# A change to a kernel

A Trainium2 kernel in Tile for eight cores. Each change is traced through the code before it is run; then its result is given, and at the end why.

## The inputs

From the reference program:

~~~python
D_MODEL = 2048
BATCH = 1
SEQ = 256
DEPTH = 1
MEM_LEN = 256
CONV_WIDTH = 1024
CONV_K = 31
SSM_WIDTH = 1024
SSM_GROUP = 16
SSM_GROUPS = SSM_WIDTH // SSM_GROUP
SSM_STATE = 64
XA_HEADS = 4
XA_HEAD_DIM = D_MODEL // XA_HEADS
D_FF = 5632
FFN_K = 3
EPS = 1e-6
DT_MIN = 1e-3
DT_MAX = 1e-1
IN_COLS = 2 * CONV_WIDTH + SSM_WIDTH + 2 * D_MODEL
kernel_name = "griffin_gated_conformer_s5_hybrid"
~~~

The reference program's inputs, by name, type and shape, before any split over the cores:

~~~text
x: bfloat16 [1, 256, 2048]
mem: bfloat16 [1, 256, 2048]
mix_norm_g: bfloat16 [1, 2048]
w_in: bfloat16 [1, 2048, 7168]
conv_dw_w: bfloat16 [1, 31, 1024]
conv_dw_b: bfloat16 [1, 1024]
conv_ln_g: bfloat16 [1, 1024]
conv_ln_b: bfloat16 [1, 1024]
conv_w_pw: bfloat16 [1, 1024, 2048]
ssm_a_re: bfloat16 [1, 64, 64]
ssm_a_im: bfloat16 [1, 64, 64]
ssm_log_dt: bfloat16 [1, 64]
ssm_b_re: bfloat16 [1, 64, 64, 16]
ssm_b_im: bfloat16 [1, 64, 64, 16]
ssm_c_re: bfloat16 [1, 64, 16, 64]
ssm_c_im: bfloat16 [1, 64, 16, 64]
ssm_d: bfloat16 [1, 1024]
ssm_w_glu: bfloat16 [1, 1024, 4096]
w_out: bfloat16 [1, 2048, 2048]
xa_norm_g: bfloat16 [1, 2048]
mem_norm_g: bfloat16 [1, 2048]
xa_w_q: bfloat16 [1, 2048, 2048]
xa_w_kv: bfloat16 [1, 2048, 4096]
xa_w_o: bfloat16 [1, 2048, 2048]
ffn_norm_g: bfloat16 [1, 2048]
ffn_w_up: bfloat16 [1, 2048, 11264]
ffn_dw_w: bfloat16 [1, 3, 11264]
ffn_w_down: bfloat16 [1, 5632, 2048]
final_norm_g: bfloat16 [2048]
~~~

## The kernel

This version passes the check below.

~~~python
import math
from concourse import mybir
import concourse.bass as bass
from concourse.masks import make_identity
BF = mybir.dt.bfloat16
F = mybir.dt.float32
H = mybir.dt.float16
A = mybir.AluOpType
ACT = mybir.ActivationFunctionType
X = mybir.AxisListType.X
AX = ("core_a", "core_b", "hbm")
G = [list(range(8))]
EPS = 1e-6
MAGIC = 12582912.0
TWO_PI = 6.2831845
S5 = 86016
GW = 123648
HC = 135936
def input_shard_spec():
    return {
        "mem": (None, None, AX),
        "xa_norm_g": (None, AX),
        "mem_norm_g": (None, AX),
        "ffn_norm_g": (None, AX),
        "conv_dw_w": (None, None, AX),
        "conv_dw_b": (None, AX),
        "conv_ln_g": (None, AX),
        "conv_ln_b": (None, AX),
        "conv_w_pw": (None, None, AX),
        "ssm_a_re": (None, AX, None),
        "ssm_a_im": (None, AX, None),
        "ssm_log_dt": (None, AX),
        "ssm_b_re": (None, AX, None, None),
        "ssm_b_im": (None, AX, None, None),
        "ssm_c_re": (None, AX, None, None),
        "ssm_c_im": (None, AX, None, None),
        "ssm_d": (None, AX),
        "w_out": (None, None, AX),
        "xa_w_q": (None, AX, None),
        "xa_w_o": (None, None, AX),
        "ffn_w_down": (None, AX, None),
    }
def kernel(tc, ins, outs):
    nc = tc.nc
    V, S, T, P, SY = nc.vector, nc.scalar, nc.tensor, nc.gpsimd, nc.sync
    sync_dep = mybir.DependencyInfo(mybir.DependencyClass.Sync, mybir.DependencyReason.DATA)
    pid = SY.partition_id()
    pidv = V.partition_id()
    with (
        tc.sbuf_pool(name="sb", bufs=1) as pool,
        tc.sbuf_pool(name="ov", bufs=1) as ov,
        tc.psum_pool(name="ps", bufs=8) as pp,
        tc.manual_schedule(),
    ):
        def sb(shape, dt, name):
            return pool.tile(shape, dt, name=name)
        def ob(shape, dt, name, off):
            return ov.tile(shape, dt, name=name, offset=off)
        def bank(name, dt=F):
            n = 512 if dt == F else 1024
            return pp.tile([128, n], dt, name=name, tag="bank")
        chain = []
        def wload(out, in_, depth=2, after=None):
            d = SY.dma_start(out=out, in_=in_)
            if after is not None:
                tc.add_manual_dep(d.ins, after.ins.name, sync_dep, reason="leave the queue to an exchange")
            if len(chain) >= depth:
                tc.add_manual_dep(d.ins, chain[-depth].ins.name, sync_dep, reason="pace weights")
            chain.append(d)
            return d
        def wloads(tile, src, parts=2, depth=2):
            n = tile.shape[1] // parts
            for i in range(parts):
                wload(tile[:, i * n : (i + 1) * n], src[:, i * n : (i + 1) * n], depth)
        cur = [None, None, 0]
        def opencc(outs_, stream):
            closecc()
            g = tc.collective(replica_groups=G, shared_outs=outs_, sems=len(outs_), stream=stream)
            cur[:] = [g, g.__enter__(), 0]
        def closecc():
            if cur[0] is not None:
                cur[0].__exit__(None, None, None)
                cur[0] = None
        def send(dst, src, **kw):
            cc = cur[1]
            r = cc.sems[cur[2]]
            cur[2] += 1
            inc = cc.remote_dma_broadcast_einops(dst, src, remote_sem=r, **kw)
            cc.wait_inc(r, inc, acquire=[dst])
        xs = ob([128, 2, 2048], BF, "xs", 77824)
        xv = ins["x"][0].rearrange("(a p) d -> p a d", p=128)
        vecg = sb([16, 128], BF, "vecg")
        vecs = sb([39, 128], BF, "vecs")
        ldt = sb([4, 2], BF, "ldt")
        Bn = sb([128, 2, 4, 16], BF, "Bn")
        Cn = sb([128, 2, 64], BF, "Cn")
        xo = sb([128, 2, 256], BF, "xo")
        ms = sb([128, 2, 256], BF, "ms")
        onb = sb([128, 1], BF, "onb")
        V.memset(onb[:], 1.0)
        dmy = sb([128, 1], F, "dmy")
        SY.dma_start(out=xs[:, :, 0:512], in_=xv[:, :, 0:512])
        S.dma_start(out=vecg[:], in_=ins["mix_norm_g"][0].rearrange("(r c) -> r c", c=128))
        SY.dma_start(out=xs[:, :, 512:1024], in_=xv[:, :, 512:1024])
        S.activation(dmy[:], onb[:], ACT.Exp)
        S.dma_start(out=ldt[:], in_=ins["ssm_log_dt"][0].rearrange("(j g) -> j g", g=2))
        SY.dma_start(out=xs[:, :, 1024:1536], in_=xv[:, :, 1024:1536])
        S.dma_start(out=vecs[0:4, :], in_=ins["ssm_a_re"][0].rearrange("(j g) p -> j (g p)", g=2))
        SY.dma_start(out=xs[:, :, 1536:2048], in_=xv[:, :, 1536:2048])
        S.dma_start(out=vecs[4:8, :], in_=ins["ssm_a_im"][0].rearrange("(j g) p -> j (g p)", g=2))
        wv = ins["w_in"][0].rearrange("(k p) c -> p k c", p=128)
        win = ob([128, 16, 896], BF, "win", 0)
        w_ssm, w_ca, w_cb, w_ga, w_gb = (win[:, :, 0:128], win[:, :, 128:256], win[:, :, 256:384], win[:, :, 384:640], win[:, :, 640:896])
        wloads(w_ssm, wv[:, :, bass.ds(2048 + pid * 128, 128)], 2, 3)
        S.dma_start(out=vecs[8:39, :], in_=ins["conv_dw_w"][0])
        for i, nm in enumerate(("ssm_b_re", "ssm_b_im")):
            S.dma_start(out=Bn[:, i], in_=ins[nm][0].rearrange("(j g) p h -> (g p) j h", g=2))
        XAG, MEG, FFG, DWB, SSD, LNG, LNB = 0, 2, 4, 6, 7, 8, 9
        wloads(w_ga, wv[:, :, bass.ds(3072 + pid * 256, 256)], 2, 3)
        for i, nm in enumerate(("ssm_c_re", "ssm_c_im")):
            SY.dma_start(out=Cn[:, i], in_=ins[nm][0].rearrange("g h p -> (g h) p"))
        SY.dma_start(out=xo[:], in_=xv[:, :, bass.ds(pid * 256, 256)])
        SY.dma_start(out=ms[:], in_=ins["mem"][0].rearrange("(a p) d -> p a d", p=128))
        wloads(w_cb, wv[:, :, bass.ds(1024 + pid * 128, 128)], 2, 3)
        wloads(w_ca, wv[:, :, bass.ds(pid * 128, 128)], 2, 3)
        wloads(w_gb, wv[:, :, bass.ds(5120 + pid * 256, 256)], 2, 3)
        kvv = ins["xa_w_kv"][0].rearrange("(k p) c -> p k c", p=128)
        wkv = ob([128, 16, 512], BF, "wkv", 28672)
        wloads(wkv[:, :, 0:256], kvv[:, :, bass.ds(pid * 256, 256)])
        gv = ins["ssm_w_glu"][0].rearrange("(k p) c -> p k c", p=128)
        wpw = ob([128, 8, 256], BF, "wpw", GW)
        wgl = ob([128, 8, 512], BF, "wgl", GW + 4096)
        wload(wgl[:, :, 256:512], gv[:, :, bass.ds(2048 + pid * 256, 256)])
        wload(wgl[:, :, 0:256], gv[:, :, bass.ds(pid * 256, 256)])
        wload(wpw[:], ins["conv_w_pw"][0].rearrange("(k p) c -> p k c", p=128))
        wq = sb([128, 2, 2048], BF, "wq")
        wloads(wq, ins["xa_w_q"][0].rearrange("(k p) c -> p k c", p=128))
        idf = sb([128, 128], F, "idf")
        make_identity(nc, idf[:])
        nhalf = sb([128, 2], F, "nhalf")
        P.memset(nhalf[:], -0.5)
        tix = ob([128, 256], F, "tix", HC + 4096)
        P.iota(tix[:], pattern=[[1, 256]], base=0, channel_multiplier=0, allow_small_or_imprecise_dtypes=True)
        bd = ob([128, 2, 640], BF, "bd", S5 + 12288)
        P.memset(bd[:], 0.0)
        vecp = sb([10, 128], BF, "vecp")
        r0 = 0
        for nm, n in (("xa_norm_g", 2), ("mem_norm_g", 2), ("ffn_norm_g", 2), ("conv_dw_b", 1), ("ssm_d", 1), ("conv_ln_g", 1), ("conv_ln_b", 1)):
            P.dma_start(out=vecp[r0 : r0 + n, :], in_=ins[nm][0].rearrange("(r c) -> r c", c=128))
            r0 += n
        epst = sb([128, 1], F, "epst")
        V.memset(epst[:], EPS)
        onh = sb([128, 1], H, "onh")
        V.memset(onh[:], 1.0)
        hp = sb([128, 30 + 256], H, "hp")
        V.memset(hp[:, 0:30], 0.0)
        ubs = [sb([128, 258], BF, f"ub{i}") for i in range(3)]
        for u in ubs:
            V.memset(u[:, 0:2], 0.0)
        idb = sb([128, 128], BF, "idb")
        V.tensor_copy(idb[:], idf[:])
        idh = sb([128, 128], H, "idh")
        V.tensor_copy(idh[:], idf[:])
        mask8 = sb([128, 8], BF, "mask8")
        mg2 = sb([128, 2], BF, "mg2")
        with nc.allow_low_precision("0/1 mask"):
            V.tensor_reduce(mask8[:], idf[:].rearrange("p (g h) -> p g h", h=16), X, A.add)
            V.tensor_reduce(mg2[:], idf[:].rearrange("p (g h) -> p g h", h=64), X, A.add)
        sel8 = sb([8, 8, 16], BF, "sel8")
        V.tensor_copy(sel8[:], idf[0:8, 0:8].unsqueeze(2).to_broadcast([8, 8, 16]))
        idg = sb([128, 16], F, "idg")
        V.tensor_reduce(idg[:], idf[:].rearrange("k (q p) -> k p q", q=8), X, A.add)
        tokm = sb([128, 8, 16], F, "tokm")
        V.tensor_scalar(tokm[:], idg[:].unsqueeze(1).to_broadcast([128, 8, 16]), 1.0 / 2048, None, A.mult)
        def rsqrt_cols(dst, src, scale):
            V.tensor_scalar(dst, src, scale, EPS, A.mult, A.add)
            return P.tensor_tensor(dst, dst, nhalf[0 : dst.shape[0], 0 : dst.shape[1]], A.pow)
        def bcast_cols(col, name, eng=None, split=1):
            ps = bank("bc_" + name)
            if split == 1:
                hl_ = sb([128, 1, 2], H, "hl_" + name)
                V.tensor_copy(hl_[:, 0], col)
            elif split:
                hl_ = sb([128, 2, 2], BF, "hl_" + name)
                V.tensor_copy(hl_[:, 0], col)
                V.tensor_tensor(hl_[:, 1], col, hl_[:, 0], A.subtract)
            for a in range(2):
                for n in range(split or 1):
                    w = hl_[:, n, a : a + 1] if split else col[:, a : a + 1]
                    T.matmul(ps[:, a * 128 : (a + 1) * 128], w.to_broadcast([128, 128]), (idf, idh, idb)[split][:], start=n == 0, stop=n == (split or 1) - 1)
            t = sb([128, 256], F, "rb_" + name)
            (S.copy if eng is None or eng is S else eng.tensor_copy)(t[:], ps[:, 0:256])
            return t
        def vec_T(src, n, name, copy=True):
            ps = bank("pv_" + name, BF)
            T.transpose(ps[:, 0:n], src[:, :], idb[0:n, 0:n])
            t = sb([128, n], F, "vT_" + name)
            if not copy:
                return t, ps
            V.tensor_copy(t[:], ps[:, 0:n])
            return t
        def proj(w, src, col, ps, ks=range(16)):
            for k in ks:
                T.matmul(ps, w[:, k, col : col + 128], src[:, k // 2, k % 2, :], start=k == 0, stop=k == 15)
        vG = vec_T(vecg, 16, "g")
        xall = ob([128, 8, 2, 256], H, "xall", 69632)
        xsq = sb([128, 8], F, "xsq")
        sc = sb([128, 20, 4], F, "sc")
        dt_, ar, u1, mg, phi, cs, sn, t1, t2, nr, ni, den, zr, zi, k1, fr, k2, t3, t4, mdt = (sc[:, i] for i in range(20))
        def x_chunk(q):
            ptx = bank(f"ptx{q}", BF)
            pv = ptx[:].rearrange("p (k t) -> p k t", k=4)
            for k in range(4):
                for a in range(2):
                    T.transpose(pv[:, k, a * 128 : (a + 1) * 128], xs[:, a, (q * 4 + k) * 128 : (q * 4 + k + 1) * 128], idb[:])
            for k in range(4):
                kc = q * 4 + k
                V.tensor_scalar(xall[:, kc // 2, kc % 2], pv[:, k], vG[:, kc : kc + 1], None, A.mult)
        def x_sq(q2):
            for a in range(2):
                jk = ob([128, 1024], BF, "jk", HC + a * 2048)
                S.activation(jk[:], xs[:, a, q2 * 1024 : (q2 + 1) * 1024], ACT.Square, accum_out=xsq[:, a * 2 + q2 : a * 2 + q2 + 1])
        ldb = sb([4, 128], BF, "ldb")
        dw2 = sb([128, 31], BF, "dw2")
        xcol = sb([128, 2], F, "xcol")
        dgw = ob([128, 31, 128], BF, "dgw", S5 + 29696)
        def dgw_part(k0, k1_):
            P.tensor_tensor(dgw[:, k0:k1_], idb[:].unsqueeze(1).to_broadcast([128, k1_ - k0, 128]), dw2[:, k0:k1_].unsqueeze(2).to_broadcast([128, k1_ - k0, 128]), A.mult)
        def frac(out, u, tmp):
            V.tensor_scalar(tmp, u, MAGIC, MAGIC, A.add, A.subtract)
            V.tensor_tensor(out, u, tmp, A.subtract)
        for g in range(2):
            V.tensor_copy(ldb[:, g * 64 : (g + 1) * 64], ldt[:, g : g + 1].to_broadcast([4, 64]))
        x_chunk(0)
        x_chunk(1)
        x_sq(0)
        pld = bank("pld", BF)
        T.transpose(pld[:, 0:4], ldb[:, :], idb[0:4, 0:4])
        S.activation(dt_, pld[:, 0:4], ACT.Exp)
        vS, pvs = vec_T(vecs, 39, "s", False)
        ai = vS[:, 4:8]
        x_chunk(2)
        x_chunk(3)
        x_sq(1)
        us = sb([128, 256], H, "us")
        pu = bank("pu")
        proj(w_ssm, xall, 0, pu[:, 0:256])
        V.reduce_sum(xcol[:], xsq[:, 0:4].rearrange("p (a q) -> p a q", a=2), axis=X)
        rsqrt_cols(xcol[:], xcol[:], 1.0 / 2048)
        V.tensor_copy(vS[:], pvs[:, 0:39])
        V.tensor_scalar(dw2[:], vS[:, 8:39], 0.5, None, A.mult)
        V.tensor_scalar(ar, vS[:, 0:4], -1e-4, None, A.min)
        V.tensor_tensor(mdt, dt_, ar, A.mult)
        V.tensor_tensor(u1, dt_, ai, A.mult)
        S.activation(mg, mdt, ACT.Exp)
        for i in range(2):
            for g in range(2):
                V.tensor_tensor(bd[:, i].rearrange("p (j x) -> p j x", x=160)[:, :, g * 16 : g * 16 + 16], Bn[:, i], mg2[:, g : g + 1].unsqueeze(2).to_broadcast([128, 4, 16]), A.mult)
        for k0 in range(0, 31, 8):
            dgw_part(k0, min(31, k0 + 8))
        cd = ob([128, 2, 8, 64], BF, "cd", HC)
        for i in range(2):
            P.tensor_tensor(cd[:, i], Cn[:, i].unsqueeze(1).to_broadcast([128, 8, 64]), mask8[:].unsqueeze(2).to_broadcast([128, 8, 64]), A.mult)
        pwb = bank("pwb", BF)
        for i in range(2):
            for j in range(4):
                T.transpose(pwb[:, (i * 4 + j) * 128 : (i * 4 + j + 1) * 128], bd[:, i, j * 128 : (j + 1) * 128], idb[:])
        WB = ob([128, 8, 128], BF, "WB", S5 + 24576)
        S.activation(WB[:].rearrange("p a b -> p (a b)"), pwb[:], ACT.Copy)
        S.activation(dmy[:], nhalf[:, 0:1], ACT.Sin)
        V.tensor_scalar(u1, u1, 1.0 / (2 * math.pi), None, A.mult)
        frac(phi, u1, k1)
        rx_ = bcast_cols(xcol[:], "x", V, 0)
        V.tensor_tensor(us[:], pu[:, 0:256], rx_[:], A.mult)
        pvp = bank("pv_p", BF)
        T.transpose(pvp[:, 0:10], vecp[:, :], idb[0:10, 0:10])
        vP = sb([128, 10], F, "vT_p")
        S.copy(vP[:], pvp[:, 0:10])
        ang = ob([128, 4, 256], F, "ang", S5 + 18432)
        kk = ob([128, 4, 256], F, "kk", HC + 5120)
        tc_ = ob([128, 4, 256], BF, "tc_", S5)
        ts_ = ob([128, 4, 256], BF, "ts_", S5 + 2048)
        hs = ob([128, 4, 256], H, "hs", HC + 12288)
        def table(jp):
            js = slice(2 * jp, 2 * jp + 2)
            for j in (2 * jp, 2 * jp + 1):
                V.tensor_scalar(ang[:, j], tix[:], phi[:, j : j + 1], None, A.mult)
            V.tensor_scalar(kk[:, js], ang[:, js], MAGIC, MAGIC, A.add, A.subtract)
            V.tensor_tensor(kk[:, js], ang[:, js], kk[:, js], A.subtract)
        def table_act(jp):
            js = slice(2 * jp, 2 * jp + 2)
            S.activation(hs[:, js], kk[:, js], ACT.Sin, scale=TWO_PI / 2)
            S.activation(hs[:, js], hs[:, js], ACT.Square, scale=math.sqrt(2.0))
            S.activation(ts_[:, js], kk[:, js], ACT.Sin, scale=TWO_PI)
        pgs = [bank(f"pg{i}") for i in range(2)]
        def gate_mm(i, w, c, ks=range(16)):
            proj(w, xall, c * 128, pgs[i][:, c * 256 : (c + 1) * 256], ks)
        gate_mm(0, w_ga, 0, range(8))
        pbs = [bank(f"pb{n}") for n in range(4)]
        for jp in range(2):
            for i in range(2):
                for j in range(2):
                    T.matmul(pbs[jp * 2 + i][:, j * 256 : (j + 1) * 256], WB[:, i * 4 + jp * 2 + j, :], us[:], start=True, stop=True)
        gate_mm(0, w_ga, 0, range(8, 16))
        gate_mm(0, w_ga, 1)
        table(0)
        table_act(0)
        table(1)
        bu = ob([128, 2, 4, 256], BF, "bu", S5 + 4096)
        zin = ob([128, 2, 4, 256], BF, "zin", S5 + 8192)
        zz = ob([128, 2, 4, 256], BF, "zz", S5 + 12288)
        tm = ob([128, 4, 4, 256], BF, "tm", S5 + 16384)
        for i in range(2):
            (S.copy if i == 0 else V.tensor_copy)(bu[:, i, 0:2].rearrange("p j t -> p (j t)"), pbs[i][:])
        table_act(1)
        V.tensor_scalar(tc_[:, 0:2], hs[:, 0:2], -1.0, 1.0, A.mult, A.add)
        V.tensor_scalar(t3, phi, 0.25, None, A.add)
        frac(fr, t3, k2)
        S.activation(sn, phi, ACT.Sin, scale=TWO_PI)
        S.activation(cs, fr, ACT.Sin, scale=TWO_PI)
        def s5_in(jp):
            js = slice(2 * jp, 2 * jp + 2)
            V.tensor_tensor(tm[:, 0, js], bu[:, 0, js], tc_[:, js], A.mult)
            V.tensor_tensor(tm[:, 3, js], bu[:, 0, js], ts_[:, js], A.mult)
            V.tensor_tensor(tm[:, 1, js], bu[:, 1, js], ts_[:, js], A.mult)
            V.tensor_tensor(tm[:, 2, js], bu[:, 1, js], tc_[:, js], A.mult)
            V.tensor_tensor(zin[:, 0, js], tm[:, 0, js], tm[:, 1, js], A.add)
            V.tensor_tensor(zin[:, 1, js], tm[:, 2, js], tm[:, 3, js], A.subtract)
        def s5_scan(j):
            for i in range(2):
                V.tensor_tensor_scan(zz[:, i, j], mg[:, j : j + 1].to_broadcast([128, 256]), zin[:, i, j], 0.0, A.mult, A.add)
        def s5_out(jp):
            js = slice(2 * jp, 2 * jp + 2)
            V.tensor_tensor(tm[:, 0, js], zz[:, 0, js], tc_[:, js], A.mult)
            V.tensor_tensor(tm[:, 1, js], zz[:, 1, js], ts_[:, js], A.mult)
            V.tensor_tensor(tm[:, 2, js], zz[:, 0, js], ts_[:, js], A.mult)
            V.tensor_tensor(tm[:, 3, js], zz[:, 1, js], tc_[:, js], A.mult)
        pt = bank("pt_m", BF)
        ptv = pt[:, 0:512].rearrange("p (c t) -> p c t", c=2)
        for c in range(2):
            for a in range(2):
                T.transpose(ptv[:, c, a * 128 : (a + 1) * 128], ms[:, a, c * 128 : (c + 1) * 128], idb[:])
        pcb = bank("pcb")
        proj(w_cb, xall, 0, pcb[:, 0:256])
        for i in range(2):
            S.copy(bu[:, i, 2:4].rearrange("p j t -> p (j t)"), pbs[2 + i][:])
        S.activation(dmy[:], onb[:], ACT.Tanh)
        s5_in(0)
        cb = sb([128, 256], F, "cb")
        V.tensor_tensor(cb[:], pcb[:, 0:256], rx_[:], A.mult)
        S.activation(cb[:], cb[:], ACT.Tanh, scale=0.5)
        pca = bank("pca")
        proj(w_ca, xall, 0, pca[:, 0:256])
        pwc = bank("pwc", BF)
        cdv = cd[:].rearrange("p i g s -> p i (g s)")
        for i in range(2):
            for j in range(4):
                T.transpose(pwc[:, (i * 4 + j) * 128 : (i * 4 + j + 1) * 128], cdv[:, i, j * 128 : (j + 1) * 128], idb[:])
        gate_mm(1, w_gb, 0, range(8))
        xg = sb([128, 2, 256], H, "xg_m")
        for c in range(2):
            S.activation(xg[:, c], ptv[:, c], ACT.Copy, scale=vP[:, MEG + c : MEG + c + 1])
        sq = sb([128, 2, 256], BF, "sqt_m")
        S.activation(sq[:], ptv, ACT.Square)
        P.tensor_tensor(t1, ar, ar, A.mult)
        P.tensor_tensor(t2, ai, ai, A.mult)
        P.tensor_tensor(den, t1, t2, A.add)
        V.reciprocal(den, den)
        P.tensor_tensor(ni, mg, sn, A.mult)
        P.tensor_tensor(nr, mg, cs, A.mult)
        P.tensor_scalar(nr, nr, -1.0, None, A.add)
        P.tensor_tensor(t1, nr, ar, A.mult)
        P.tensor_tensor(t2, ni, ai, A.mult)
        P.tensor_tensor(t3, ni, ar, A.mult)
        P.tensor_tensor(t4, nr, ai, A.mult)
        P.tensor_tensor(zr, t1, t2, A.add)
        P.tensor_tensor(zi, t3, t4, A.subtract)
        P.tensor_tensor(zr, zr, den, A.mult)
        P.tensor_tensor(zi, zi, den, A.mult)
        P.tensor_scalar(t1, zr, -1.0, None, A.mult)
        P.tensor_scalar(t2, zi, -1.0, None, A.mult)
        mall = ob([128, 8, 2, 256], H, "all_m", 77824)
        es_m = sb([128, 8, 2], F, "es_m")
        opencc([es_m[:], mall[:]], "a")
        s5_scan(0)
        ca = sb([128, 256], F, "ca")
        V.tensor_tensor(ca[:], pca[:, 0:256], rx_[:], A.mult)
        V.scalar_tensor_tensor(hp[:, 30:286], cb[:], 1.0, ca[:], A.add, A.mult)
        s5_scan(1)
        V.tensor_scalar(tc_[:, 2:4], hs[:, 2:4], -1.0, 1.0, A.mult, A.add)
        s5_in(1)
        pcv = bank("pcv")
        def conv(k0, k1_):
            for k in range(k0, k1_):
                T.matmul(pcv[:, 0:256], dgw[:, k], hp[:, k : k + 256], start=k == 0, stop=k == 30, skip_group_check=True)
        conv(0, 5)
        psm = bank("sq_m")
        for a in range(2):
            for c in range(2):
                T.matmul(psm[:, a : a + 1], sq[:, c, a * 128 : (a + 1) * 128], onb[:], start=c == 0, stop=c == 1)
        conv(5, 31)
        gate_mm(1, w_gb, 0, range(8, 16))
        st = sb([128, 2], F, "st_m")
        WC = ob([128, 8, 128], BF, "WC", S5 + 26624)
        wct = ob([128, 4, 4, 128], BF, "wct", HC + 10240)
        for n, (i, z) in enumerate(((0, zr), (1, zi), (0, t2), (1, t1))):
            if n == 0:
                S.activation(st[:], psm[:, 0:2], ACT.Copy)
            for j in range(4):
                S.activation(wct[:, n, j], pwc[:, (i * 4 + j) * 128 : (i * 4 + j + 1) * 128], ACT.Copy, scale=z[:, j : j + 1])
        send(es_m[:], st[:], repeat="R p f -> S p R f")
        send(mall[:], xg[:], repeat="R p c f -> S p R c f")
        hes = sb([128, 8, 4], F, "hes")
        yall = ob([128, 8, 256], H, "yall", HC + 4096)
        hl = ob([128, 8, 256], H, "hl", HC)
        KA = ob([128, 8, 2, 256], H, "KA", 45056)
        opencc([hes[:], yall[:], hl[:], KA[:]], "b")
        P.tensor_tensor(WC[:, 0:4], wct[:, 0], wct[:, 1], A.subtract)
        P.tensor_tensor(WC[:, 4:8], wct[:, 2], wct[:, 3], A.add)
        dgd = sb([128, 128], BF, "dgd")
        V.tensor_scalar(dgd[:], idb[:], vP[:, SSD : SSD + 1], None, A.mult)
        s5_scan(2)
        hc = sb([128, 256], H, "hc")
        V.tensor_scalar(hc[:], pcv[:, 0:256], vP[:, DWB : DWB + 1], None, A.add)
        hsq = sb([128, 256], BF, "hsq")
        S.activation(hsq[:], hc[:], ACT.Square)
        s5_scan(3)
        colm = sb([128, 2], F, "colm")
        V.reduce_sum(colm[:], es_m[:].rearrange("p r f -> p f r"), axis=X)
        rsqrt_cols(colm[:], colm[:], 1.0 / 2048)
        s5_out(0)
        s5_out(1)
        V.tensor_tensor(tm[:, 0], tm[:, 0], tm[:, 1], A.subtract)
        V.tensor_tensor(tm[:, 2], tm[:, 2], tm[:, 3], A.add)
        kvT = sb([128, 2, 2, 256], H, "kvT")
        def kv_mm(i, c, pk=None, ks=range(16)):
            pk = bank(f"pk{i}{c}") if pk is None else pk
            proj(wkv, mall, i * 256 + c * 128, pk[:, 0:256], ks)
            return pk
        pxo = bank("pxo", BF)
        pxv = pxo[:, 0:512].rearrange("p (c t) -> p c t", c=2)
        for c in range(2):
            for a in range(2):
                T.transpose(pxv[:, c, a * 128 : (a + 1) * 128], xo[:, a, c * 128 : (c + 1) * 128], idb[:])
        phs = bank("phs")
        for a in range(2):
            T.matmul(phs[:, a : a + 1], hc[:, a * 128 : (a + 1) * 128], onh[:], start=True, stop=True)
            T.matmul(phs[:, 2 + a : 3 + a], hsq[:, a * 128 : (a + 1) * 128], onb[:], start=True, stop=True)
        hst = sb([128, 4], F, "hst")
        S.activation(hst[:], phs[:, 0:4], ACT.Copy, scale=1.0 / 1024)
        send(hes[:], hst[:], repeat="R p f -> S p R f")
        gate_mm(1, w_gb, 1)
        pk00 = kv_mm(0, 0)
        py = bank("py")
        T.matmul(py[:, 0:256], dgd[:], us[:], start=True, stop=False)
        for j in range(4):
            for q, w in ((0, 0), (2, 4)):
                T.matmul(py[:, 0:256], WC[:, w + j, :], tm[:, q, j], start=False, stop=(j == 3 and q == 2))
        y = sb([128, 256], H, "y")
        S.activation(y[:], py[:, 0:256], ACT.Gelu_apprx_tanh)
        S.activation(dmy[:], onb[:], ACT.Silu)
        lc = sb([128, 8], F, "lc")
        hm = sb([128, 4], F, "hm")
        V.reduce_sum(hm[:], hes[:].rearrange("p r f -> p f r"), axis=X)
        V.tensor_tensor(lc[:, 4:6], hm[:, 0:2], hm[:, 0:2], A.mult)
        V.tensor_tensor(lc[:, 2:4], hm[:, 2:4], lc[:, 4:6], A.subtract)
        V.tensor_scalar(lc[:, 2:4], lc[:, 2:4], 0.0, EPS, A.max, A.add)
        P.tensor_tensor(lc[:, 2:4], lc[:, 2:4], nhalf[:], A.pow)
        gt = sb([128, 2, 2, 256], F, "gt")
        for i in range(2):
            V.tensor_tensor(gt[:, i], pgs[i][:].rearrange("p (c t) -> p c t", c=2), rx_[:].unsqueeze(1).to_broadcast([128, 2, 256]), A.mult)
            S.activation(gt[:, i], gt[:, i], ACT.Tanh, scale=0.5)
        send(yall[:], y[:], repeat="R p f -> S p R f")
        d3 = sb([3, 11, 128], BF, "d3")
        d3f = d3[:].rearrange("k t c -> k (t c)")
        for src, dst, n in ((0, 0, 704), (5632 + 640, 704, 64), (5632, 768, 640)):
            SY.dma_start(out=d3f[:, dst : dst + n], in_=ins["ffn_dw_w"][0, :, bass.ds(src + pid * 704, n)])
        gq = sb([8, 256], BF, "gq")
        SY.dma_start(out=gq[:], in_=ins["final_norm_g"].rearrange("(q f) -> q f", q=8))
        wout = ob([128, 16, 256], BF, "wout", S5)
        wloads(wout, ins["w_out"][0].rearrange("(k p) c -> p k c", p=128))
        wloads(wkv[:, :, 256:512], kvv[:, :, bass.ds(2048 + pid * 256, 256)], 4)
        wo = ob([128, 16, 256], BF, "wo", S5 + 8192)
        wloads(wo, ins["xa_w_o"][0].rearrange("(k p) c -> p k c", p=128), 2, 3)
        def kv_out(i, c, pk):
            return V.tensor_tensor(kvT[:, i, c], pk[:, 0:256], rm_[:], A.mult)
        def kv_proj(i, c):
            return kv_out(i, c, kv_mm(i, c))
        V.tensor_tensor(lc[:, 6:8], hm[:, 0:2], lc[:, 2:4], A.mult)
        pk01 = kv_mm(0, 1, None, range(12))
        lnr = bcast_cols(lc[:, 2:4], "lnr")
        lnm = bcast_cols(lc[:, 6:8], "lnm", None, 2)
        rm_ = bcast_cols(colm[:], "m", S)
        kv_mm(0, 1, pk01, range(12, 16))
        hn = sb([128, 256], F, "hn")
        V.tensor_tensor(hn[:], hc[:], lnr[:], A.mult)
        V.tensor_tensor(hn[:], hn[:], lnm[:], A.subtract)
        hlo = sb([128, 256], H, "hlo")
        S.activation(hlo[:], hn[:], ACT.Silu, bias=vP[:, LNB : LNB + 1], scale=vP[:, LNG : LNG + 1])
        send(hl[:], hlo[:], repeat="R p f -> S p R f")
        kv_out(0, 0, pk00)
        kv_out(0, 1, pk01)
        send(KA[:], kvT[:, 0], repeat="R p c f -> S p R c f")
        mall2 = ob([128, 2, 8, 256], H, "mall2", 69632)
        VA = ob([128, 8, 2, 256], H, "VA", 45056 + 8192)
        srx = ob([128, 8, 258], H, "srx", S5 + 14336 + 8192 + 4160)
        PA = ob([128, 4, 2, 2, 128], H, "PA", S5 + 14336 + 8192 + 8320)
        opencc([mall2[:, 0], mall2[:, 1], srx[:], VA[:, :, 0], VA[:, :, 1], PA[:]], "a")
        xT = sb([128, 2, 256], BF, "xT")
        S.activation(xT[:], pxv, ACT.Copy)
        hxg = sb([128, 2], F, "hxg")
        V.tensor_scalar(hxg[:], vP[:, XAG : XAG + 2], 0.5, None, A.mult)
        xTg = sb([128, 2, 256], F, "xTg")
        for m in range(2):
            V.tensor_scalar(xTg[:, m], xT[:, m], vP[:, XAG + m : XAG + m + 1], None, A.mult)
        WqT = ob([128, 16, 2, 128], BF, "WqT", 45056 + 16384)
        for q in range(4):
            pwq = bank(f"pwq{q}", BF)
            for d in range(4):
                for kt in range(2):
                    T.transpose(pwq[:, (d * 2 + kt) * 128 : (d * 2 + kt + 1) * 128], wq[:, kt, (q * 4 + d) * 128 : (q * 4 + d + 1) * 128], idb[:])
            (S.copy if q % 2 == 0 else V.tensor_copy)(WqT[:, q * 4 : q * 4 + 4].rearrange("p d k c -> p (d k c)"), pwq[:])
        tgb = sb([128, 2, 256], F, "tgb")
        yb = ob([128, 2, 256], F, "yb", S5 + 18432)
        ya = ob([128, 2, 256], F, "ya", S5 + 16384)
        mix = sb([128, 2, 256], H, "mix")
        for c in range(2):
            pgb = bank(f"pgb{c}")
            for r in range(8):
                T.matmul(pgb[:, 0:256], wgl[:, r, 256 + c * 128 : 256 + (c + 1) * 128], yall[:, r], start=r == 0, stop=r == 7)
            S.activation(tgb[:, c], pgb[:, 0:256], ACT.Tanh, scale=0.5)
            pga = bank(f"pga{c}")
            for r in range(8):
                T.matmul(pga[:, 0:256], wgl[:, r, c * 128 : (c + 1) * 128], yall[:, r], start=r == 0, stop=r == 7)
            V.scalar_tensor_tensor(yb[:, c], tgb[:, c], 1.0, pga[:, 0:256], A.add, A.mult)
            V.scalar_tensor_tensor(yb[:, c], gt[:, 1, c], 1.0, yb[:, c], A.add, A.mult)
        for c in range(2):
            pya = bank(f"pya{c}")
            for r in range(8):
                T.matmul(pya[:, 0:256], wpw[:, r, c * 128 : (c + 1) * 128], hl[:, r], start=r == 0, stop=r == 7)
            V.scalar_tensor_tensor(ya[:, c], gt[:, 0, c], 1.0, pya[:, 0:256], A.add, A.mult)
            mix_i = V.scalar_tensor_tensor(mix[:, c], yb[:, c], 0.5, ya[:, c], A.mult, A.add)
            send(mall2[:, c], mix[:, c], repeat="R p f -> S p R f")
        Mt = ob([128, 2, 1024], H, "Mt", HC + 10240)
        for hp_ in range(2):
            for kt in range(2):
                pm = bank(f"pm{kt}{hp_}")
                for hh in range(2):
                    h = hp_ * 2 + hh
                    for d in range(4):
                        T.matmul(pm[:, hh * 256 : (hh + 1) * 256], WqT[:, h * 4 + d, kt, :], KA[:, h * 2 + d // 2, d % 2, :], start=d == 0, stop=d == 3)
                S.activation(Mt[:, kt, hp_ * 512 : (hp_ + 1) * 512], pm[:], ACT.Copy, scale=512 ** -0.5)
        upv = ins["ffn_w_up"][0].rearrange("(k p) c -> p k c", p=128)
        wupa = ob([128, 16, 704], BF, "wupa", 0)
        wupb = ob([128, 16, 704], BF, "wupb", 22528)
        def wup_part(n, after=None, depth=3):
            half, k4 = n % 8 // 4, n % 4
            c0, c1 = ((0, 384), (384, 704))[half]
            wload((wupa, wupb)[n // 8][:, k4 * 4 : k4 * 4 + 4, c0:c1], upv[:, k4 * 4 : k4 * 4 + 4, bass.ds(n // 8 * 5632 + pid * 704 + c0, c1 - c0)], depth, after=after)
        wup_part(0, mix_i)
        wup_part(1)
        x2 = ob([128, 2, 256], F, "x2", GW + 0)
        x2g = ob([128, 2, 256], H, "x2g", GW + 2048)
        sq2 = ob([128, 2, 256], BF, "sq2", GW + 3072)
        pw0 = [bank("pwo0"), bank("pwo1")]
        for c in range(2):
            for m in range(2):
                for r in range(8):
                    T.matmul(pw0[m][:, 0:256], wout[:, 2 * r + c, m * 128 : (m + 1) * 128], mall2[:, c, r], start=(c == 0 and r == 0), stop=(c == 1 and r == 7))
        for m in range(2):
            V.scalar_tensor_tensor(x2g[:, m], pw0[m][:, 0:256], hxg[:, m : m + 1], xTg[:, m], A.mult, A.add)
        for m in range(2):
            V.scalar_tensor_tensor(x2[:, m], pw0[m][:, 0:256], 0.5, xT[:, m], A.mult, A.add)
            S.activation(sq2[:, m], x2[:, m], ACT.Square)
        sp = ob([128, 4, 2, 258], H, "sp", S5 + 14336 + 8192)
        pSs = [bank(f"pS{n}") for n in range(4)]
        for kt in range(2):
            for n in range(4):
                a, c = n // 2, n % 2
                T.matmul(pSs[n][:], x2g[:, kt, a * 128 : (a + 1) * 128], Mt[:, kt, c * 512 : (c + 1) * 512], start=kt == 0, stop=kt == 1)
        pq = bank("pq")
        for a in range(2):
            for kt in range(2):
                T.matmul(pq[:, a : a + 1], sq2[:, kt, a * 128 : (a + 1) * 128], onb[:], start=kt == 0, stop=kt == 1)
        for n in range(4):
            a, c = n // 2, n % 2
            (V.tensor_copy if c == 0 else S.copy)(sp[:, 2 * c : 2 * c + 2, a, 0:256], pSs[n][:].rearrange("p (h m) -> p h m", h=2))
        for a in range(2):
            V.tensor_scalar(sp[:, :, a, 256:258], pq[:, a : a + 1].unsqueeze(1).to_broadcast([128, 4, 2]), 1.0 / 2048, None, A.mult)
        send(srx[:], sp[:].rearrange("p h a f -> p (h a) f"), rearrange="R p S f -> S p R f")
        pk10 = kv_mm(1, 0)
        v0_i = kv_out(1, 0, pk10)
        send(VA[:, :, 0], kvT[:, 1, 0], repeat="R p f -> S p R f")
        S.activation(dmy[:], onb[:], ACT.Exp)
        pk11 = kv_mm(1, 1)
        v1_i = kv_out(1, 1, pk11)
        send(VA[:, :, 1], kvT[:, 1, 1], repeat="R p f -> S p R f")
        paq = bank("paq")
        for r in range(8):
            T.matmul(paq[:, 0:1], idh[:], srx[:, r, 256:257], start=r == 0, stop=r == 7)
        pa = bank("pa")
        for r in range(8):
            T.matmul(pa[:, 0:256], idh[:], srx[:, r, 0:256], start=r == 0, stop=r == 7)
        sm = sb([128, 8], F, "sm")
        rsqrt_cols(sm[:, 1:2], paq[:, 0:1], 1.0)
        V.reduce_max(sm[:, 2:3], pa[:, 0:256], axis=X)
        V.scalar_tensor_tensor(sm[:, 3:4], sm[:, 2:3], -1.0, sm[:, 1:2], A.mult, A.mult)
        pe = sb([128, 256], H, "pe")
        S.activation(pe[:], pa[:, 0:256], ACT.Exp, bias=sm[:, 3:4], scale=sm[:, 1:2], accum_out=sm[:, 4:5])
        V.reciprocal(sm[:, 5:6], sm[:, 4:5])
        pdg = sb([128, 128], H, "pdg")
        V.tensor_scalar(pdg[:], idh[:], sm[:, 5:6], None, A.mult)
        wup_part(2, v0_i)
        wup_part(3, v1_i)
        VO = ob([128, 8, 256], H, "VO", 77824 + 4096)
        pvo = [bank(f"pvo{h}") for h in range(4)]
        def vo_half(c, hs_):
            for h in hs_:
                for mt in range(2):
                    for d in (c, c + 2):
                        T.matmul(pvo[h][:, mt * 256 : (mt + 1) * 256], VA[:, h * 2 + d // 2, c, mt * 128 : (mt + 1) * 128], wo[:, h * 4 + d, :], start=(c == 0 and d == 0 and mt == 0), stop=(c == 1 and d == 3), skip_group_check=True)
        vo_half(0, range(4))
        ppt = bank("ppt")
        for mt in range(2):
            T.matmul(ppt[:, mt * 128 : (mt + 1) * 128], pe[:, mt * 128 : (mt + 1) * 128], pdg[:], start=True, stop=True)
        PT = sb([128, 2, 128], H, "PT")
        pt_i = V.tensor_copy(PT[:].rearrange("p m t -> p (m t)"), ppt[:, 0:256])
        send(PA[:].rearrange("p h a m t -> p (h a) m t"), PT[:], repeat="R p m t -> S p R m t")
        x3a = ob([128, 2, 8, 256], BF, "x3a", S5)
        es3 = sb([128, 8, 2], F, "es3")
        opencc([x3a[:, 0], x3a[:, 1], es3[:]], "b")
        x2f = ob([128, 2, 256], F, "x2f", GW + 9216)
        for m in range(2):
            V.tensor_scalar(x2f[:, m], x2[:, m], vP[:, FFG + m : FFG + m + 1], None, A.mult)
        vo_half(1, range(4))
        vo_i = None
        for h in range(4):
            i_ = (S.copy if h % 2 == 0 else V.tensor_copy)(VO[:, h * 2 : h * 2 + 2].rearrange("p m c -> p (m c)"), pvo[h][:])
            vo_i = i_ if h == 1 else vo_i
        wup_part(4, pt_i)
        wup_part(5)
        x3 = ob([128, 2, 256], F, "x3", GW + 4096)
        x3g = ob([128, 2, 256], BF, "x3g", GW + 6144)
        x3h = ob([128, 2, 256], H, "x3h", GW + 7168)
        sq3 = ob([128, 2, 256], BF, "sq3", GW + 8192)
        for c in range(2):
            px = bank(f"px{c}")
            for hm in range(8):
                T.matmul(px[:, 0:256].rearrange("p (a t) -> p a t", a=2), VO[:, hm, c * 128 : (c + 1) * 128], PA[:, hm // 2, :, hm % 2, :], start=hm == 0, stop=hm == 7)
            V.scalar_tensor_tensor(x3g[:, c], px[:, 0:256], vP[:, FFG + c : FFG + c + 1], x2f[:, c], A.mult, A.add)
            V.tensor_tensor(x3[:, c], px[:, 0:256], x2[:, c], A.add)
            S.activation(sq3[:, c], x3[:, c], ACT.Square)
            send(x3a[:, c], x3g[:, c], repeat="R p f -> S p R f")
        pd3 = bank("pd3", BF)
        for t in range(11):
            T.transpose(pd3[:, t * 4 : t * 4 + 3], d3[:, t, :], idb[0:3, 0:3])
        dw3 = sb([128, 11, 4], F, "dw3")
        V.tensor_copy(dw3[:, :, 0:3], pd3[:, 0:44].rearrange("p (t k) -> p t k", k=4)[:, :, 0:3])
        pgf = bank("pgf")
        T.matmul(pgf[:, 0:256], sel8[:].rearrange("q b p -> q (b p)"), gq[:], start=True, stop=True)
        gF = ob([128, 256], BF, "gF", HC + 14336)
        S.activation(gF[:], pgf[:, 0:256], ACT.Copy)
        pq3 = bank("pq3")
        for a in range(2):
            for c in range(2):
                T.matmul(pq3[:, a : a + 1], sq3[:, c, a * 128 : (a + 1) * 128], onb[:], start=c == 0, stop=c == 1)
        st3 = sb([128, 2], F, "st_x3")
        st_i = S.activation(st3[:], pq3[:, 0:2], ACT.Copy)
        send(es3[:], st3[:], repeat="R p f -> S p R f")
        for n in range(6, 16):
            wup_part(n, st_i if n == 6 else None, 4)
        wdn = ob([128, 6, 2048], BF, "wdn", 45056)
        for k in range(5):
            for c in range(2):
                wload(wdn[:, k, c * 1024 : (c + 1) * 1024], ins["ffn_w_down"][0, k * 128 : (k + 1) * 128, c * 1024 : (c + 1) * 1024], 4)
        wload(wdn[0:64, 5], ins["ffn_w_down"][0, 640:704], 4)
        for c in range(2):
            V.tensor_copy(x3h[:, c].rearrange("p (a s t) -> p s a t", a=2, s=8), x3[:, c].rearrange("p (s a t) -> p s a t", s=8, a=2))
        px3 = bank("px3", H)
        xpad = ob([128, 2048], H, "xpad", S5 + 14336)
        x3t = ob([128, 256], H, "x3t", S5 + 18432)
        P.memset(xpad[:], 0.0)
        for a in range(2):
            for c in range(2):
                T.transpose(px3[:, (a * 2 + c) * 128 : (a * 2 + c + 1) * 128], x3h[:, c, a * 128 : (a + 1) * 128], idh[:])
        V.tensor_copy(xpad[:, bass.ds(pidv * 256, 256)], px3[:, 256:512])
        S.activation(x3t[:], px3[:, 0:256], ACT.Copy)
        def perm(ap):
            return ap.rearrange("p (a s t) -> p s a t", a=2, s=8)
        def nat(ap):
            return ap.rearrange("p (s a t) -> p s a t", s=8, a=2)
        act = ob([128, 6, 256], BF, "act", S5 + 8192)
        sg = ob([128, 6, 256], BF, "sg", S5 + 11264)
        val5 = sb([64, 256], BF, "val5")
        part = ob([128, 2, 2048], H, "part", 69632)
        frx = ob([128, 2, 8, 256], H, "frx", 69632 + 8192)
        col3 = sb([128, 2], F, "col_r3")
        w5 = ob([128, 16, 128], BF, "w5", 69632)
        def up_mm(j, pj, c):
            wj = w5[:] if j == 5 else wupa[:, :, j * 128 : (j + 1) * 128] if j < 5 else wupb[:, :, (j - 6) * 128 : (j - 5) * 128]
            for r in range(8):
                T.matmul(pj[:, 0:256], wj[:, 2 * r + c], x3a[:, c, r], start=(c == 0 and r == 0), stop=(c == 1 and r == 7))
        def up_out(j, pj):
            ub = ubs[j % 3]
            V.tensor_tensor(ub[:, 2:258], pj[:, 0:256], r3[:], A.mult)
            cv = pool.tile([128, 256], F, name="cv", tag="cv", bufs=2)
            V.tensor_scalar(cv[:], ub[:, 2:258], dw3[:, j, 2 : 3], None, A.mult)
            V.scalar_tensor_tensor(cv[:], ub[:, 1:257], dw3[:, j, 1 : 2], cv[:], A.mult, A.add)
            V.scalar_tensor_tensor(cv[:], ub[:, 0:256], dw3[:, j, 0 : 1], cv[:], A.mult, A.add)
            if j < 5:
                S.activation(sg[:, j], cv[:], ACT.Silu)
            elif j == 5:
                S.activation(sg[0:64, 5], cv[0:64], ACT.Silu)
                S.activation(dmy[:], onb[:], ACT.Sqrt)
                V.tensor_copy(val5[:], cv[64:128])
                V.tensor_tensor(perm(act[0:64, 5]), nat(sg[0:64, 5]), nat(val5[:]), A.mult)
            else:
                V.tensor_tensor(perm(act[:, j - 6]), nat(sg[:, j - 6]), nat(cv[:]), A.mult)
        for n, j in enumerate((0, 1, 2, 3, 4, 6, 7, 8, 9, 10, 5)):
            if n == 0:
                pj0_, pj1_ = bank("pj0"), bank("pj1")
                up_mm(0, pj0_, 0)
                up_mm(1, pj1_, 0)
                up_mm(0, pj0_, 1)
                pj = pj0_
            elif n == 1:
                up_mm(1, pj1_, 1)
                pj = pj1_
            else:
                pj = bank(f"pj{j}")
                up_mm(j, pj, 0)
                up_mm(j, pj, 1)
            if n == 0:
                V.reduce_sum(col3[:], es3[:].rearrange("p r f -> p f r"), axis=X)
                rsqrt_cols(col3[:], col3[:], 1.0 / 2048)
                held = pj
                continue
            if n == 1:
                r3 = bcast_cols(col3[:], "r3")
                up_out(0, held)
            up_out(j, pj)
            if n == 3:
                P.tensor_copy(w5[:, :, 0:64], wupa[:, :, 640:704])
            if n == 7:
                P.tensor_copy(w5[:, :, 64:128], wupb[:, :, 640:704])
            if n == 8:
                fall = ob([128, 2, 8, 256], BF, "fall", 0)
                fl = ob([128, 2, 8, 256], H, "fl", 8192)
                rs = sb([128, 2, 8], F, "rs")
                opencc([frx[:, 0], fl[:, 0], rs[:, 0], frx[0:96, 1], frx[96:128, 1], fl[:, 1], rs[:, 1]], "a")
        order = (0, 1, 2, 3, 4, 5)
        ov_ = outs[0][0].rearrange("(s a p) (q f) -> a (p q) s f", s=8, a=2, q=8)
        fss = []
        def reduce_half(a):
            f4 = ob([128, 4, 256], H, "f4", S5 + 22528 + a * 6144)
            f2 = ob([128, 2, 256], H, "f2", S5 + 24576 + a * 6144)
            fz = ob([128, 256], H, "fz", S5 + 25600 + a * 6144)
            V.tensor_tensor(f4[:], frx[:, a, 0:4], frx[:, a, 4:8], A.add)
            V.tensor_tensor(f2[:], f4[:, 0:2], f4[:, 2:4], A.add)
            V.tensor_tensor(fz[:], f2[:, 0], f2[:, 1], A.add)
            fs = sb([128, 4], F, f"fs{a}")
            junk = ob([128, 256], BF, "junk", S5 + 26624 + a * 6144)
            S.activation(junk[:], fz[:], ACT.Square, accum_out=fs[:, 0:1])
            fg = ob([128, 256], H, "fg", S5 + 27136 + a * 6144)
            V.tensor_tensor(fg[:], fz[:], gF[:], A.mult)
            send(fl[:, a], fg[:], repeat="R (q p) f -> S (p q) R f", sizes=dict(q=8))
            fss.append(fs)
        def norm_half(a):
            pn = bank(f"pn{a}")
            T.matmul(pn[:, 0:1], tokm[:].rearrange("k q p -> k (q p)"), fss[a][:, 0:1], start=True, stop=True)
            S.activation(fss[a][:, 1:2], pn[:, 0:1], ACT.Sqrt, bias=epst[:])
        def recip_half(a):
            V.reciprocal(fss[a][:, 2:3], fss[a][:, 1:2])
            send(rs[:, a], fss[a][:, 2:3], repeat="R (q p) f -> S (p q) (R f)", sizes=dict(q=8))
        def finish_half(a, on):
            for h in range(2):
                for r in range(h * 4, h * 4 + 4):
                    if on[r] == "S":
                        S.activation(fall[:, a, r], fl[:, a, r], ACT.Copy, scale=rs[:, a, r : r + 1])
                    else:
                        (P if on[r] == "P" else V).tensor_scalar(fall[:, a, r], fl[:, a, r], rs[:, a, r : r + 1], None, A.mult)
                SY.dma_start(out=ov_[a][:, h * 4 : h * 4 + 4], in_=fall[:, a, h * 4 : h * 4 + 4])
        def send_part(a, q0=0, q1=8):
            send(frx[q0 * 16 : q1 * 16, a], part[:, a, q0 * 256 : q1 * 256], rearrange="R (S p) (q f) -> S (q p) R f", sizes=dict(p=16, q=q1 - q0))
        def down_mm(a, c0, n_, j, pf, start, stop):
            kk_ = 64 if j == 5 else 128
            T.matmul(pf[:, 0:n_], act[0:kk_, j, a * 128 : (a + 1) * 128], wdn[0:kk_, j, c0 : c0 + n_], start=start, stop=stop)
        pf0 = [bank(f"pf0{q}") for q in range(4)]
        for n, j in enumerate(order):
            for q in range(4):
                down_mm(0, q * 512, 512, j, pf0[q], n == 0, n == 5)
        for q in range(4):
            (V.tensor_copy if q % 2 == 0 else S.copy)(part[:, 0, q * 512 : (q + 1) * 512], pf0[q][:])
        own = part[:, 0, bass.ds(pidv * 256, 256)]
        V.tensor_tensor(own, own, x3t[:], A.add)
        send_part(0)
        for q, (c0, n_) in enumerate(((0, 512), (512, 512), (1024, 512), (1536, 256), (1792, 256))):
            pf = bank(f"pf1{q}")
            for n, j in enumerate(order):
                down_mm(1, c0, n_, j, pf, n == 0, n == 5)
            if q == 2:
                norm_half(0)
            V.tensor_tensor(part[:, 1, c0 : c0 + n_], pf[:, 0:n_], xpad[:, c0 : c0 + n_], A.add)
            if q == 0:
                reduce_half(0)
            if q == 2:
                recip_half(0)
                send_part(1, 0, 6)
        send_part(1, 6, 8)
        finish_half(0, "SSSVVVSP")
        reduce_half(1)
        norm_half(1)
        recip_half(1)
        finish_half(1, "VVVSVVSP")
        closecc()
~~~

## The check

Each version is built for the chip and then run in the instruction-level simulator with its race detector on. The run must end, and the outputs must be finite and agree with the reference within bounds. A version can fail by a data race, a semaphore race, a deadlock, NaN or inf, wrong values, a read of memory that it has not written, or a refusal by the build. The simulator fills memory that was never written with NaN and refuses most reads of bytes that still belong to an earlier tile. Tile gives a tile its slot at its first write; tiles of one tag take their slots in the order in which the code first writes them, while other ready work may be reordered; a deadlock over slots is found when the kernel is built.

## Change 1, to the kernel above

~~~diff
--- before.py
+++ after.py
@@ -46,6 +46,7 @@
     sync_dep = mybir.DependencyInfo(mybir.DependencyClass.Sync, mybir.DependencyReason.DATA)
     pid = SY.partition_id()
     pidv = V.partition_id()
+    pidt = T.partition_id()
     with (
         tc.sbuf_pool(name="sb", bufs=1) as pool,
         tc.sbuf_pool(name="ov", bufs=1) as ov,
@@ -127,14 +128,14 @@
         kvv = ins["xa_w_kv"][0].rearrange("(k p) c -> p k c", p=128)
         wkv = ob([128, 16, 512], BF, "wkv", 28672)
         wloads(wkv[:, :, 0:256], kvv[:, :, bass.ds(pid * 256, 256)])
+        wq = sb([128, 2, 2048], BF, "wq")
+        wloads(wq, ins["xa_w_q"][0].rearrange("(k p) c -> p k c", p=128))
         gv = ins["ssm_w_glu"][0].rearrange("(k p) c -> p k c", p=128)
         wpw = ob([128, 8, 256], BF, "wpw", GW)
         wgl = ob([128, 8, 512], BF, "wgl", GW + 4096)
         wload(wgl[:, :, 256:512], gv[:, :, bass.ds(2048 + pid * 256, 256)])
         wload(wgl[:, :, 0:256], gv[:, :, bass.ds(pid * 256, 256)])
         wload(wpw[:], ins["conv_w_pw"][0].rearrange("(k p) c -> p k c", p=128))
-        wq = sb([128, 2, 2048], BF, "wq")
-        wloads(wq, ins["xa_w_q"][0].rearrange("(k p) c -> p k c", p=128))
         idf = sb([128, 128], F, "idf")
         make_identity(nc, idf[:])
         nhalf = sb([128, 2], F, "nhalf")
@@ -660,6 +661,20 @@
         T.matmul(pgf[:, 0:256], sel8[:].rearrange("q b p -> q (b p)"), gq[:], start=True, stop=True)
         gF = ob([128, 256], BF, "gF", HC + 14336)
         S.activation(gF[:], pgf[:, 0:256], ACT.Copy)
+        w5 = ob([128, 16, 128], BF, "w5", 69632)
+        def up_mm(j, pj, c):
+            wj = w5[:] if j == 5 else wupa[:, :, j * 128 : (j + 1) * 128] if j < 5 else wupb[:, :, (j - 6) * 128 : (j - 5) * 128]
+            if j < 4:
+                for r in range(1, 8):
+                    q = (pidt + r) & 7
+                    T.matmul(pj[:, 0:256], wj[:, bass.ds(2 * q + c, 1)].rearrange("p k m -> p (k m)"), x3a[:, c, bass.ds(q, 1)].rearrange("p r f -> p (r f)"), start=False, stop=(c == 1 and r == 7))
+                return
+            for r in range(8):
+                T.matmul(pj[:, 0:256], wj[:, 2 * r + c], x3a[:, c, r], start=(c == 0 and r == 0), stop=(c == 1 and r == 7))
+        pjs = [bank(f"pj{j}") for j in range(4)]
+        for c in range(2):
+            for j in range(4):
+                T.matmul(pjs[j][:, 0:256], wupa[:, bass.ds(2 * pidt + c, 1), j * 128 : (j + 1) * 128].rearrange("p k m -> p (k m)"), x3g[:, c], start=c == 0, stop=False)
         pq3 = bank("pq3")
         for a in range(2):
             for c in range(2):
@@ -695,11 +710,6 @@
         part = ob([128, 2, 2048], H, "part", 69632)
         frx = ob([128, 2, 8, 256], H, "frx", 69632 + 8192)
         col3 = sb([128, 2], F, "col_r3")
-        w5 = ob([128, 16, 128], BF, "w5", 69632)
-        def up_mm(j, pj, c):
-            wj = w5[:] if j == 5 else wupa[:, :, j * 128 : (j + 1) * 128] if j < 5 else wupb[:, :, (j - 6) * 128 : (j - 5) * 128]
-            for r in range(8):
-                T.matmul(pj[:, 0:256], wj[:, 2 * r + c], x3a[:, c, r], start=(c == 0 and r == 0), stop=(c == 1 and r == 7))
         def up_out(j, pj):
             ub = ubs[j % 3]
             V.tensor_tensor(ub[:, 2:258], pj[:, 0:256], r3[:], A.mult)
@@ -718,7 +728,7 @@
                 V.tensor_tensor(perm(act[:, j - 6]), nat(sg[:, j - 6]), nat(cv[:]), A.mult)
         for n, j in enumerate((0, 1, 2, 3, 4, 6, 7, 8, 9, 10, 5)):
             if n == 0:
-                pj0_, pj1_ = bank("pj0"), bank("pj1")
+                pj0_, pj1_ = pjs[0:2]
                 up_mm(0, pj0_, 0)
                 up_mm(1, pj1_, 0)
                 up_mm(0, pj0_, 1)
@@ -727,7 +737,7 @@
                 up_mm(1, pj1_, 1)
                 pj = pj1_
             else:
-                pj = bank(f"pj{j}")
+                pj = pjs[j] if j < 4 else bank(f"pj{j}")
                 up_mm(j, pj, 0)
                 up_mm(j, pj, 1)
             if n == 0:
~~~

### Trace

1. The diff, hunk by hunk.
   - Hunk 1 adds `pidt = T.partition_id()`, a register value on the tensor engine.
   - Hunk 2 moves the `wq` tile and its two paced loads ahead of the `wgl` and `wpw` loads. It touches the `chain` list.
   - Hunk 3 moves `w5` and `up_mm` to just after `gF`. It gives `up_mm` a branch for `j < 4` that uses ranks `(pidt + r) & 7`, r = 1..7. It opens four banks, `pjs`, and issues eight matmuls from the core's own `x3g` with `wupa[:, bass.ds(2 * pidt + c, 1), ...]`.
   - Hunk 4 removes the old `w5` and `up_mm`.
   - Hunks 5 and 6 replace `bank("pj0")`, `bank("pj1")` and `bank(f"pj{j}")` for j < 4 by entries of `pjs`.

2. Moved `wq`. The order in `chain` becomes wkv, wkv, wq, wq, wgl, wgl, wpw. Each load depends on one two places earlier, which is always earlier in the list. `wq` sits in pool `sb` with a slot of its own, and its first read is the `pwq` transposes, much later. `wgl` and `wpw` are first read by `pgb` and `pya`, also later, and loads precede reads by name. Closed.

3. Accumulation flags. For j = 0 the early pass runs c = 0 with `start=True`, then c = 1 with `start=False`, both `stop=False`. Later `up_mm(0, pj0_, 0)` runs seven matmuls with `start=False`, then `up_mm(0, pj0_, 1)` runs seven with stop at c = 1, r = 7. The total is 2 + 14 = 16 products, as in the removed loop. Each `pjs` bank is its own bank, so one group's `first_mm` does not clear another's written bits; the Trainium skill's PSUM page gives the clear region as one 2 KiB bank by the quadrants written. The groups interleave by bank and stay correct.

4. Do the ranks add up? For partition id 5, r = 1..7 gives 6, 7, 0, 1, 2, 3, 4, and the early pass supplies rank 5. For id 0 it gives 1..7. Row block `2 * q + c` reaches at most 15 of 16. The send of `x3g[:, c]` with "R p f -> S p R f" files it under the sender's rank, and `xo` takes `pid * 256`, so own rank is the id. The own operand `x3g[:, c]` is BF [128, 256], the same data as `x3a[:, c, pid]`. Both V writes of `x3g` come before the early matmuls. Closed.

5. Legality. Weights are [128, 128] BF in SBUF, moving is [128, 256] BF in SBUF, output is 256 fp32 in one bank. Dimension k has size 1, so merging `(k m)` leaves unit step. `&` on a register value and `T.partition_id()` are not used elsewhere in the printed code; `V.partition_id()` with `bass.ds` is. No printed line refuses them, so a small doubt remains.

6. Banks. First writes run px0, px1, pd3, pgf, pjs0..3, pq3, px3, bc_r3, pj4, pj6. While the four `pjs` are held, pq3, px3, bc_r3 and pj4 make eight live at most. pj6 needs one back: pq3 is released by `st_i`, px3 by the copies, and `pjs[0]` by `up_out(0, held)`, all earlier in the code. No cycle forms over slots.

7. Who writes the `wupa` bytes before the early pass? The early pass reads columns `j * 128 : (j + 1) * 128` for j = 0..3, thus 0..511, at row block `2 * pidt + c`. The writer is `wup_part(n)`: `half, k4 = n % 8 // 4, n % 4` and `c0, c1 = ((0, 384), (384, 704))[half]`.
   - n = 0..3: columns 0..383, k blocks 0-3, 4-7, 8-11, 12-15.
   - n = 4: columns 384..703, k 0-3.
   - n = 5: columns 384..703, k 4-7.
   - n = 6: columns 384..703, k 8-11.
   - n = 7: columns 384..703, k 12-15.

   Parts 0 and 1 are issued after `mix_i`, 2 and 3 after `vo_half` is set up, 4 and 5 after `pt_i`. Parts 6 to 15 come from `for n in range(6, 16): wup_part(n, st_i if n == 6 else None, 4)`, which stands after `pq3`, after the early matmuls.

8. Trips of the early pass. j = 0 reads columns 0..127, j = 1 128..255, j = 2 256..383: all in parts 0-3, loaded earlier for every k. j = 3 reads columns 384..511, in the second half. On core 0 it reads k = 0 and 1, from part 4. On core 3 it reads k = 6 and 7, from part 5. On core 4 it reads k = 8 and 9, which only part 6 writes. On core 7 it reads k = 14 and 15, which only part 7 writes.

9. Could a dependency still put the load first? The read precedes the write in the code, so the tracked hazard is write-after-read: the load of part 6 must wait for the matmul. It also carries `after=st_i`, and `st_i` needs `pq3`, whose matmuls follow the early ones on the tensor queue; the Trainium skill's TensorE page has matmuls start and complete in program order. No schedule brings part 6 forward.

10. What lies there? For k = 8, column 384, the offset is (8 * 704 + 384) * 2 = 12032 bytes in the `ov` pool. `win`, 28672 bytes from offset 0, covers it. So cores 4 to 7 read bytes under the name `wupa` that no `wupa` load has filled and that still hold `win`'s data. The simulator refuses such a read.

11. The remaining places. `w5` is first written by the P copy at n == 3 as before, and its read at j = 5 is last. `up_mm(3, ...)` in the loop comes after all loads, so only the early pass is exposed. The `x3a` reads with a register index stay behind the waits that acquire `x3a[:, c]`.

12. Weighing. The read of `wupa` at j = 3 on cores 4 to 7 is certain on every schedule and is met before any wrong output. The doubt about register arithmetic is only possible. The forecast is a refused read of bytes still belonging to an earlier tile.

Verdict before the run: it reads memory that it has not written, or goes out of bounds (chance of passing: 4 in 100).

### Result

The version read memory that it had not written, or went out of bounds.

~~~text
concourse.bass_interp.WorkerFailure: Worker process crashed during simulation: 5 (exit code 1), 6 (exit code 1), 7 (exit code 1), 8 (exit code 1)
Worker 5 raised RuntimeError: Attempt to read data for sbuf tensor wupa_946 (id: 114) accessed memory that's potentially conflicting with
- win_131 (line 59, id: 16)
(The other workers' errors are in this exception's `raised`, and on stderr.)
~~~

## Trying a fix

Steps 7, 8 and 10 found this fault. The message's `wupa_946` and `win_131` are the two tiles of step 10; the crash line's workers 5 to 8 fit step 8's cores 4 to 7 counted from one. The early pass must stop at column 383.

~~~diff
--- before.py
+++ after.py
@@ -665,5 +665,5 @@
         def up_mm(j, pj, c):
             wj = w5[:] if j == 5 else wupa[:, :, j * 128 : (j + 1) * 128] if j < 5 else wupb[:, :, (j - 6) * 128 : (j - 5) * 128]
-            if j < 4:
+            if j < 3:
                 for r in range(1, 8):
                     q = (pidt + r) & 7
@@ -672,7 +672,7 @@
             for r in range(8):
                 T.matmul(pj[:, 0:256], wj[:, 2 * r + c], x3a[:, c, r], start=(c == 0 and r == 0), stop=(c == 1 and r == 7))
-        pjs = [bank(f"pj{j}") for j in range(4)]
+        pjs = [bank(f"pj{j}") for j in range(3)]
         for c in range(2):
-            for j in range(4):
+            for j in range(3):
                 T.matmul(pjs[j][:, 0:256], wupa[:, bass.ds(2 * pidt + c, 1), j * 128 : (j + 1) * 128].rearrange("p k m -> p (k m)"), x3g[:, c], start=c == 0, stop=False)
         pq3 = bank("pq3")
@@ -738,5 +738,5 @@
                 pj = pj1_
             else:
-                pj = pjs[j] if j < 4 else bank(f"pj{j}")
+                pj = pjs[j] if j < 3 else bank(f"pj{j}")
                 up_mm(j, pj, 0)
                 up_mm(j, pj, 1)
~~~

Groups 0 to 2 read columns 0 to 383, which parts 0 to 3 fill for all 16 row blocks before the early pass. Group 3 returns to eight ranks per c, with `start` at its first product. Three held banks instead of four leave more of the eight free. What remains is the register-indexed read of `x3a`, which cores 4 to 7 never reached; its rank stays in 0 to 7, so the risk is small. Chance of passing: 88 in 100.

The patched version passed the check.

The run confirms that with the early pass on groups 0 to 2 the check passes, the register-indexed reads of `x3a` included; the patched version was not run on a chip. The patch cures the fault and adds no order. It gives up the early products of group 3. Another place to mend is the load order: parts 6 and 7 could be issued before the early pass, but part 6 could then no longer take `after=st_i`, since `st_i` is made only after that pass. No run tested this.

## Why change 1 failed

The rule that, in most reads, every byte read needs an earlier write under that tile's name is the checker's. Before the change, each read of `wupa` stood in the loop after `for n in range(6, 16)`, so all eight parts of `wupa` preceded it in the code and Tile made the reads wait for them.

The change put the early j = 3 matmuls before parts 6 and 7, which alone fill the row blocks that ids 4 to 7 read there. A chip would be harmed (not run): by the code, those matmuls would multiply leftover `win` weights into the sum.

The trace in hindsight. The forecast was right. Steps 7 and 8 decided it. Step 7's "2 and 3 after `vo_half` is set up" is false: `wup_part(2, v0_i)` and `wup_part(3, v1_i)` stand before `vo_half` is defined, with dependencies on `v0_i` and `v1_i`. The finding is untouched, since both still precede the early pass. Step 9 argued only part 6, which serves ids 4 and 5; part 7, for 6 and 7, also stands after the read, in the same loop. Step 5's doubt about `T.partition_id()` and `&` is settled: the build accepted them, since the failure came in simulation, and the patched version passed with both in use.

To carry over. When a matmul is moved ahead of part of its weight loads, map the column and k range of each load against every tile index and every core's register-chosen row block, because only some cores may reach the part not yet loaded.
